# A change to a kernel

A Trainium2 kernel in Tile. Each change is traced through the code before it is run; then its result is given, and at the end why.

## The inputs

From the reference program:

~~~python
D_MODEL = 2048
BATCH = 1
SEQ = 256
DEPTH = 1
CHUNK = 64
Q_BLOCK = 128
EPS = 1e-6
DN_HEADS = 8
DN_DK = 128
DN_DV = 128
CONV_K = 4
FOX_HEADS = 8
FOX_DH = 128
DN_QK = DN_HEADS * DN_DK
DN_V = DN_HEADS * DN_DV
FOX_W = FOX_HEADS * FOX_DH
MIX_WIDTH = DN_V + FOX_W
CONV_CH = 2 * DN_QK + DN_V
IN_SIZES = (DN_QK, DN_QK, DN_V, DN_V, DN_HEADS, DN_HEADS, FOX_W, FOX_W, FOX_W, FOX_HEADS)
IN_WIDTH = 2 * DN_QK + 2 * DN_V + 2 * DN_HEADS + 3 * FOX_W + FOX_HEADS
N_GROUPS = 4
EXPERTS_PER_GROUP = 8
TOP_K = 2
D_EXPERT = 512
kernel_name = 'hybrid_deltanet_fox_hmoe_block'
_drawn_inputs = setup_inputs
def setup_inputs(seed: int = 0) -> dict:
    key = jax.random.key(seed)
    ks = jax.random.split(key, 24)
    f32 = jnp.float32
    L, D = DEPTH, D_MODEL
    nrm = lambda k_, shape, fan: jax.random.normal(k_, shape, f32) * (fan ** -0.5)
    dt = jax.random.uniform(ks[8], (L, DN_HEADS), f32, 0.001, 0.1)
    return {
        'x': jax.random.normal(ks[0], (BATCH, SEQ, D), f32),
        'c': jax.random.normal(ks[1], (BATCH, D), f32),
        'w_ada': nrm(ks[2], (L, D, 6 * D), D),
        'b_ada': 0.01 * jax.random.normal(ks[3], (L, 6 * D), f32),
        'norm1_g': 1.0 + 0.01 * jax.random.normal(ks[4], (L, D), f32),
        'w_in': nrm(ks[5], (L, D, IN_WIDTH), D),
        'conv_w': nrm(ks[6], (L, CONV_K, CONV_CH), CONV_K),
        'a_log': jnp.log(jax.random.uniform(ks[7], (L, DN_HEADS), f32, 1.0, 16.0)),
        'dt_bias': dt + jnp.log(-jnp.expm1(-dt)),
        'dn_onorm_g': 1.0 + 0.01 * jax.random.normal(ks[9], (L, DN_DV), f32),
        'fox_f_bias': jax.random.uniform(ks[10], (L, FOX_HEADS), f32, 1.0, 3.0),
        'w_out': nrm(ks[11], (L, MIX_WIDTH, D), MIX_WIDTH),
        'norm2_g': 1.0 + 0.01 * jax.random.normal(ks[12], (L, D), f32),
        'w_router_group': nrm(ks[13], (L, D, N_GROUPS), D),
        'b_router_group': 0.01 * jax.random.normal(ks[14], (L, N_GROUPS), f32),
        'w_router_expert': nrm(ks[15], (L, D, N_GROUPS * EXPERTS_PER_GROUP), D),
        'b_router_expert': 0.01 * jax.random.normal(ks[16], (L, N_GROUPS * EXPERTS_PER_GROUP), f32),
        'w1': nrm(ks[17], (L, N_GROUPS, EXPERTS_PER_GROUP, D, D_EXPERT), D),
        'w3': nrm(ks[18], (L, N_GROUPS, EXPERTS_PER_GROUP, D, D_EXPERT), D),
        'w2': nrm(ks[19], (L, N_GROUPS, EXPERTS_PER_GROUP, D_EXPERT, D), D_EXPERT),
        'final_g': 1.0 + 0.01 * jax.random.normal(ks[20], (D,), f32),
    }
def setup_inputs(seed=0):
    import zlib
    import numpy as np
    out = dict(_drawn_inputs(seed))
    spreads = {}
    factors = {'norm1_g': 3.947,
     'dn_onorm_g': 2.68,
     'norm2_g': 3.351,
     'b_router_group': 32.671,
     'b_router_expert': 3.198,
     'final_g': 32.804}
    for name, (base, spread) in spreads.items():
        noise = np.random.default_rng([zlib.crc32(name.encode()), seed]).standard_normal(out[name].shape)
        drawn = base * np.exp(spread * noise) if base else spread * noise
        out[name] = __import__('jax').numpy.asarray(drawn.astype(out[name].dtype))
    for name, factor in factors.items():
        out[name] = (out[name] * factor).astype(out[name].dtype)
    return out
~~~

## The kernel

This version passes the check below. Parts that the changes do not touch are left out, as marked.

~~~python
from contextlib import ExitStack
import concourse.bass as bass
import concourse.tile as tile
from concourse import mybir
from concourse._compat import with_exitstack
F32 = mybir.dt.float32
FR = mybir.dt.float32r
BF = mybir.dt.bfloat16
I32 = mybir.dt.int32
AF = mybir.ActivationFunctionType
OP = mybir.AluOpType
AX = mybir.AxisListType
PSUM = bass.MemoryType.PSUM
P = 128
D = 2048
T = 256
NJ = D // P
IN_W = 7192
ADA_W = 6 * D
NE = 32
DE = 512
EPS = 1e-6
BIG = 1.0e30
SLOTS = 64
RB = 9
RC = 8
GA = 1
WB = 5
LW1 = 2
# ... lines 30 to 35 stand in the diff
PN = 0
PD = 0
PH = 0
PC = 0
PF = 0
LP = (1024,)
NF = 2
AHEAD = 2
ADA_GAP = -23.0
C_LOAD = 1.28
C_ADA = 0.86
C_STEP = 2.7
C_HEAD = 0.27
NS = 10
KQ = 4
MAN = ''
MAN1 = 'PS'
YO = 4
YR = 3
C_INIT = 5.0
ORDER = (0, 1, 2, 3, 4, 5, 6)
JORD = (0, 1, 2, 3)
DB = 4
SY = 1
YD = 2
Y2 = 2
CB = 4
# ... lines 63 to 69 stand in the diff
CAP = SLOTS
O_QA, O_KA, O_VA, O_ZA, O_AB, O_QB, O_KB, O_VB, O_F = 0, 1024, 2048, 3072, 4096, 4112, 5136, 6160, 7184
EARLY_COLS = (O_KA, O_QA, O_VA, O_ZA, O_ZA + 512, O_VB, O_VB + 512)
# ... lines 73 to 79 stand in the diff
    f = np.arange(P)[None, :]
    k = np.zeros((P, C_W), np.float32)
    k[:, C_ID:C_ID + P] = p == f
    k[:, C_TRI:C_TRI + P] = f >= p
    k[:, C_STR:C_STR + P] = f > p
    k[:, C_NEG:C_NEG + P] = np.where(f < p, -BIG, 0.0)
    k[:, C_FOX:C_FOX + P] = np.where(f > p, -BIG, 0.0)
    k[:, C_FOX + 2 * P:C_FOX + 3 * P] = np.where(f > p, -BIG, 0.0)
    k[:, C_LEV:C_LEV + P] = p // 16 == f // 16
    for i in range(1, 3):
        b = 8 << i
        k[:, C_LEV + i * P:C_LEV + (i + 1) * P] = (p // (2 * b) == f // (2 * b)) & (p // b % 2 == 0) & (f // b % 2 == 1)
    c = np.arange(32)[None, :]
    k[:, C_STK:C_STK + 32] = p % 32 == c
# ... lines 94 to 97 left out
S_DT, S_AL, S_FB, S_RG, S_RE, S_DN, S_W = 0, 8, 16, 24, 28, 60, 188
@with_exitstack
def block_kernel(ctx: ExitStack, tc: tile.TileContext, x, w_mod, w_gate, w_in, w_ab, w_out, w_router, w1, w3, w2,
                 vecs, rows, small, consts, out, dbg=None):
# ... lines 102 to 106 left out
    cp = ctx.enter_context(tc.tile_pool(name="cp", bufs=1))
    V = cp.tile([P, V_W], F32, name="V")
    SM = cp.tile([P, S_W], F32, name="SM")
    KC = cp.tile([P, C_LATE], F32, name="KC")
    MOD = cp.tile([P, 3, 512], F32, name="MOD")
    nc.sync.dma_start(V, vecs)
    nc.scalar.dma_start(KC, consts[:, 0:C_LATE])
    ident = KC[:, C_ID:C_ID + P]
    strict = KC[:, C_STR:C_STR + P]
    ones = cp.tile([P, P], F32, name="ones")
    nc.vector.memset(ones, 1.0)
# ... lines 118 to 121 left out
    nc.gpsimd.memset(MOD, 0.0)
    hst = ExitStack()
    hpool = hst.enter_context(tc.tile_pool(name="hpool", bufs=1, side="right"))
    wst = ExitStack()
    fst = ExitStack()
    fr = fst.enter_context(tc.tile_pool(name="fr", bufs=1))
    fw = fst.enter_context(tc.tile_pool(name="fw", bufs=1))
    fm = fst.enter_context(tc.tile_pool(name="fm", bufs=1))
    ps_acc = wst.enter_context(tc.tile_pool(name="ps_acc", bufs=4, space=PSUM))
    ps_ada = wst.enter_context(tc.tile_pool(name="ps_ada", bufs=1, space=PSUM))
    front = ExitStack()
    ps_s = front.enter_context(tc.tile_pool(name="ps_s", bufs=3, space=PSUM))
    kp = front.enter_context(tc.tile_pool(name="kp", bufs=1))
    pst1 = ExitStack()
    p1 = pst1.enter_context(tc.tile_pool(name="p1", bufs=1))
    def slot(name, dt=F32):
# ... lines 138 to 152 stand in the diff
    nc.vector.scalar_tensor_tensor(sc_t, sc_t, 1.0, V[:, V_C:V_C + NJ], op0=OP.add, op1=OP.mult)
    nc.vector.tensor_scalar(sc_t, sc_t, 0.5, None, op0=OP.mult)
    cbc = p1.tile([P, NJ, 32], F32, name="cbc")
    nc.vector.tensor_copy(cbc, sc_t[:, :, None].to_broadcast([P, NJ, 32]))
    def rsq(dst, ss, scale, n, e=nhalf):
        nc.gpsimd.tensor_scalar(dst, ss, scale, EPS, op0=OP.mult, op1=OP.add)
        nc.gpsimd.tensor_tensor(dst, dst, e[:, :n], op=OP.pow)
    dummy = fw.tile([P, 1024], F32, name="dummy", tag="wL", bufs=3)
    ssx = cp.tile([P, 2], F32, name="ssx")
    ssp = cp.tile([P, 2, 2], F32, name="ssp")
    for t in range(2):
        for u in range(2):
            nc.scalar.activation(dummy, xq[t][u], AF.Square, accum_out=ssp[:, t, u:u + 1])
    nc.vector.tensor_reduce(ssx, ssp, axis=AX.X, op=OP.add)
    rx = cp.tile([P, 2], F32, name="rx")
    rsq(rx, ssx, 1.0 / D, 2)
    xT = [slot("xT").rearrange("p (j t) -> p j t", j=4) for _ in range(4)]
# ... lines 170 to 172 left out
    def x_transpose(j):
        pt = ps_s.tile([P, T], F32, name="pt", tag="s")
        for t in range(2):
            nc.tensor.transpose(pt[:, t * P:(t + 1) * P], xq[t][j // 8][:, j % 8 * P:(j % 8 + 1) * P], ident)
        nc.scalar.activation(xT[j // 4][:, j % 4], pt, AF.Copy)
    def ada_load(g, n, q):
        wt = p1.tile([P, 4, 512], F32, name="mt", tag="mt", bufs=R1)
        nc.sync.dma_start(wt, w_mod[g, n, q])
        return wt
    M1 = cp.tile([P, 2, NJ], F32, name="M1")
    hH = hpool.tile([P, NJ, T], FR, name="hH")
    hL = hpool.tile([P, NJ, T], FR, name="hL")
    def ada_dve(wt, acc, q):
        for i in range(4):
            j = 4 * q + i
            if j == 0:
                nc.vector.tensor_scalar(acc, wt[:, i], sc_t[:, j:j + 1], None, op0=OP.mult)
            else:
                nc.vector.scalar_tensor_tensor(acc, wt[:, i], sc_t[:, j:j + 1], acc, op0=OP.mult, op1=OP.add)
    def mod_T(n):
        ps = ps_ada.tile([P, 512], F32, name="ada", tag="ada")
        mrow = p1.tile([P, 512], F32, name="mrow", tag="mrow", bufs=2)
        arow = p1.tile([P, 512], F32, name="arow", tag="arow", bufs=2)
        for q in range(4):
            wt = ada_load(0, n, q)
            ada_dve(wt, arow, q)
            yield 1
            wt = ada_load(1, n, q)
            for i in range(4):
                nc.tensor.matmul(ps[32 * i:32 * i + 32], cbc[:, 4 * q + i, :], wt[:, i],
                                 start=q == 0, stop=q == 3, tile_position=(0, 32 * i))
            if q == 3:
                nc.scalar.activation(mrow, ps, AF.Copy)
                rows_1[n] = (mrow, arow)
            yield 1
    rows_1 = {}
    def mod_fin(n):
        src = rows_1[n]
        pt = ps_s.tile([P, 2, 4], F32, name="ptm", tag="s")
        for k, row, sel in ((1, src[0], kc(C_STK, 1)), (0, src[1], ones[:, 0:1])):
            for b in range(4):
                nc.tensor.matmul(pt[:, k, b:b + 1], row[:, b * P:(b + 1) * P], sel, start=True, stop=True)
        d = M1[:, :, 4 * n:4 * n + 4]
        nc.vector.tensor_tensor(d, pt, V[:, V_SH:V_SH + 32].rearrange("p (k j) -> p k j", k=2)[:, :, 4 * n:4 * n + 4],
                                op=OP.add)
        d = d[:, 1]
        nc.vector.scalar_tensor_tensor(d, d, 1.0, V[:, V_N1 + 4 * n:V_N1 + 4 * n + 4], op0=OP.add, op1=OP.mult)
        for j in range(4 * n, 4 * n + 4):
            hf = p1.tile([P, T], F32, name="hf", tag="hf", bufs=3)
            nc.scalar.activation(hf, xT[n][:, j - 4 * n], AF.Identity, scale=M1[:, 1, j:j + 1], bias=M1[:, 0, j:j + 1])
            nc.scalar.activation(hH[:, j], hf, AF.Copy)
            nc.vector.tensor_tensor(hL[:, j], hf, hH[:, j].bitcast(F32), op=OP.subtract)
    clock = [0.0, 0.0]
    mod_col = {2: 0, 4: 1, 3: 2, 5: 2}
    ada_todo = [(g, j) for g in (2, 4, 3, 5) for j in range(NJ)]
    ada_got = []
    ada_ps = []
    def ada_get():
        g, j = ada_todo.pop(0)
        wt = fp.tile([P, D], F32, name="at", tag="at", bufs=ARB)
# ... lines 233 to 249 stand in the diff
            (nc.scalar, nc.gpsimd, nc.sync)[PQ].dma_start(S2, m[0:P:32].rearrange("i (q j) -> i q j", j=NJ))
            (nc.scalar, nc.gpsimd, nc.sync)[PQ].dma_start(m[0:P:32], rows[:, 3])
        done.add(("ada", g))
    def ada_some(k):
        for _ in range(k):
            if ada_todo:
                ada_get()
            if len(ada_got) > ALAG or (ada_got and not ada_todo):
                ada_use()
    urgent, heads, active, lazy = [], [], [], []
    done = set()
    def early_(gen, off):
        while True:
            if off:
                with tc.high_priority(off):
                    r = next(gen, None)
            else:
                r = next(gen, None)
# ... lines 268 to 270 left out
    def pump():
        if urgent and next(urgent[0], None) is None:
            urgent.pop(0)
        while len(active) < NF:
# ... lines 275 to 278 left out
            active.append(ready[0][1])
        for _ in range(min(HP, len(active))):
            g = active.pop(0)
            r = next(g, None)
            if r is not None:
                active.append(g)
                clock[0] += r
        for g in list(lazy):
            if next(g, None) is None:
                lazy.remove(g)
# ... lines 289 to 292 left out
        while not all(k in done for k in keys):
# ... lines 294 to 301 left out
    def w_load():
        src, c0, j0 = w_todo.pop(0)
        raw = fr.tile([P, 2, 512], F32, name="wr", tag="wr", bufs=WB)
        clock[1] += C_LOAD
        nc.sync.dma_start(raw, src[c0, j0 // 2])
        w_raw.append((j0, raw))
    def w_next():
        while len(w_ready) <= AHEAD and (w_raw or w_todo):
# ... lines 310 to 314 left out
            nc.scalar.activation(H, rw, AF.Copy)
# ... lines 316 to 322 left out
            w_ready.append((j0, H, L))
        return w_ready.pop(0)
    def acc_pair(pool, tag):
        return [pool.tile([P, 512], F32, name="acc", tag=tag) for _ in range(2)]
# ... lines 327 to 331 left out
    def step(acc, form, lh, ll, first, last, before=None):
        acc = halves(acc, form)
        for _ in range(2):
            j0, H, L = w_next()
            clock[0] += C_STEP
            if before:
                before(j0)
            for a, (wt, hs) in enumerate(((H, lh), (H, ll), (L, lh))):
                for j in (j0, j0 + 1):
                    ht = hs[j // 4][:, j % 4]
                    st, sp_ = j == first and a == 0, j == last and a == 2
                    if form == "T":
                        for b in range(4):
                            nc.tensor.matmul(acc[b], wt[:, j - j0, b * P:(b + 1) * P], ht,
                                             start=st and b % 2 == 0, stop=sp_, skip_group_check=True)
                    else:
                        for t in range(2):
                            nc.tensor.matmul(acc[t], ht[:, t * P:(t + 1) * P], wt[:, j - j0], start=st, stop=sp_)
                if b_now[0] == 3:
                    ada_n()
                pump()
    def ada_n():
        while ada_todo and clock[1] + ADA_GAP < clock[0]:
# ... lines 355 to 361 stand in the diff
    def proj(form, lh=None, ll=None, before=None):
        acc = acc_pair(ps_acc, "acc")
        for q in range(4):
            step(acc, form, lh or hHb, ll or hLb, 0, NJ - 1, before)
            ada_n()
        if form == "T":
            return acc
        drain_urgent()
        return acc
    wab = p1.tile([P, NJ, 32], F32, name="wab")
    nc.gpsimd.memset(wab, 0.0)
    order = ExitStack()
    ET = mybir.EngineType
    EM = dict(P=ET.PE, D=ET.DVE, A=ET.Activation, G=ET.Pool, S=ET.SP)
    if MAN1:
        order.enter_context(tc.manual_schedule(engines={EM[k] for k in MAN1}))
    acc_k = acc_pair(ps_acc, "acc")
    rot = [acc_pair(ps_acc, "acc"), acc_pair(ps_s, "s")]
    spill = {}
    def spilled(name, c, b, acc):
        form = "T" if c < 3 else "B"
        step(acc, form, hHb, hLb, 4 * b, 4 * b + 3)
        if b == 0:
            spill[name] = slot("spill")
        for u in range(2):
            sl = spill[name][:, u * 512:(u + 1) * 512]
            if b == 0:
                nc.scalar.activation(sl, acc[u], AF.Copy)
# ... lines 390 to 401 stand in the diff
        for c in range(7):
            for _ in range(MP[c]):
                next(m)
            if c == 6:
                mod_fin(b + 1)
            if c == 0:
                step(acc_k, "T", hHb, hLb, 0, NJ - 1)
            else:
# ... lines 410 to 416 stand in the diff
    if ms:
        order2.enter_context(tc.manual_schedule(engines=ms))
    b_now[0] = 3
    gp = ps_s.tile([P, T], F32, name="gp", tag="s")
    for j in range(NJ):
        i = j % 4
        for hi, hp in enumerate((hH, hL)):
            nc.tensor.matmul(gp[32 * i:32 * i + 32], wab[:, j], hp[:, j].bitcast(F32),
                             start=j < 4 and hi == 0, stop=j >= NJ - 4 and hi == 1, tile_position=(0, 32 * i))
    gs = kp.tile([P, T], F32, name="gs")
    nc.scalar.activation(gs, gp, AF.Copy)
    pst1.close()
    fp = front.enter_context(tc.tile_pool(name="fp", bufs=1, reuse_waits="tile"))
# ... lines 430 to 444 left out
    nc.scalar.activation(pick, ident[0:32, 0:8], AF.Copy)
    def row_bcast(ps, hd, c0, n, stop):
        for a, g in enumerate((growH, growL)):
            nc.tensor.matmul(ps, pick[:, hd:hd + 1].to_broadcast([32, P]), g[:, c0:c0 + n], start=a == 0,
                             stop=stop and a == 1, skip_group_check=True)
    s_count = [0]
    def s_tile(shape, name):
        s_count[0] += 1
        if s_count[0] % 4 == 0 and SA:
            return ps_ada.tile(shape, F32, name=name, tag="ada")
        return ps_s.tile(shape, F32, name=name, tag="s")
    def gates():
# ... lines 457 to 464 left out
        for t in range(2):
            nc.vector.tensor_tensor(W[:, t, 0:8], G[:, t, 0:8], SM[:, S_DT:S_DT + 8], op=OP.add)
            nc.vector.tensor_tensor(W[:, t, 8:16], G[:, t, 16:24], SM[:, S_FB:S_FB + 8], op=OP.add)
        nc.vector.tensor_scalar(W[:, :, 8:16], W[:, :, 8:16], -1.0, None, op0=OP.mult)
        nc.vector.tensor_scalar(dnh, SM[:, S_DN:S_DN + P], 0.5, None, op0=OP.mult)
# ... lines 470 to 474 left out
        nc.scalar.activation(al, SM[:, S_AL:S_AL + 8], AF.Exp)
        nc.scalar.activation(eb, G[:, :, 8:16], AF.Exp, scale=-1.0)
        nc.scalar.activation(E1, W, AF.Abs)
        nc.scalar.activation(E1, E1, AF.Exp, scale=-1.0)
# ... lines 479 to 492 left out
        for _ in range(8):
            yield 1
        pg = s_tile([P, 2, 2, 32], "pg")
        for t in range(2):
            nc.tensor.matmul(pg[:, 0, t], triu, gl[:, t], start=True, stop=True)
            nc.tensor.matmul(pg[:, 1, t], ones, gl[:, t], start=True, stop=True)
# ... lines 499 to 501 left out
        pr = s_tile([P, 2, T], "pr")
        for t in range(2):
            nc.tensor.matmul(pr[0:32, 0, t * P:(t + 1) * P], gl[:, t], triu, start=True, stop=True)
        nc.tensor.matmul(pr[0:32, 1, 0:P], lf[:, 0], triu, start=True, stop=True)
        nc.tensor.matmul(pr[0:32, 1, P:], lf[:, 0], ones, start=True, stop=False)
        nc.tensor.matmul(pr[0:32, 1, P:], lf[:, 1], triu, start=False, stop=True)
        for c0, src in ((0, pr[0:32, 0]), (256, pr[0:32, 1, 0:P]), (384, pr[0:32, 1])):
            n = src.shape[-1]
            nc.scalar.activation(growH[:, c0:c0 + n], src, AF.Copy)
            nc.vector.tensor_tensor(growL[:, c0:c0 + n], src, growH[:, c0:c0 + n].bitcast(F32), op=OP.subtract)
        done.add("gates")
        yield 1
    def head_data(name, w, bufs):
        return fp.tile([P, w, T], F32, name=name, tag=name, bufs=bufs)
    def conv_silu(ps, blk, dst):
        acc = dst
        cw = V[:, V_CW:V_CW + 96]
        nc.scalar.activation(acc, ps, AF.Copy, scale=cw[:, 72 + blk:73 + blk])
        for s in range(1, 4):
            tap = (3 - s) * 24 + blk
            nc.vector.scalar_tensor_tensor(acc[:, s:], ps[:, :T - s], cw[:, tap:tap + 1], acc[:, s:],
                                           op0=OP.mult, op1=OP.add)
        th = fp.tile([P, T], F32, name="cth", tag="cth", bufs=CB)
        nc.scalar.activation(th, acc, AF.Tanh, scale=0.5)
        nc.vector.scalar_tensor_tensor(dst, th, 1.0, acc, op0=OP.add, op1=OP.mult)
    live = {"kq": 0, "dec": 0, "vT": 0, "ev": 0}
# ... lines 528 to 536 left out
    def evac(acc, scale=1.0):
# ... lines 538 to 558 left out
    def z_gen(gr):
        for t in range(2):
            g = spill[f"z{gr}"][:, t * 512:(t + 1) * 512].rearrange("p (h d) -> p h d", h=4)
            gz[gr, t] = g
            for u in range(2):
                zs = g[:, 2 * u:2 * u + 2]
                th = fp.tile([P, 2, P], F32, name="zth", tag="cth", bufs=CB)
# ... lines 566 to 570 left out
    def dn_group(gr):
# ... lines 572 to 576 left out
        def norms():
            yield from wait_for("gates", ("kq", gr, 0), ("kq", gr, 1))
            for h in range(4):
                pt = s_tile([P, 2, 2, P], "ptk")
# ... lines 581 to 610 left out
    def dn_pre(gr, br2s):
# ... lines 612 to 655 left out
        for _ in range(YD):
# ... lines 657 to 667 left out
        for i in (1, 0):
            n = 3 - i
            r = 17 * i + 1
            xs = Xd[:, :, 16 * (i + 1):64].rearrange("p q (k c) -> p q c k", c=16)[:, :, i + 1:4]
# ... lines 672 to 688 left out
        for _ in range(Y2):
# ... lines 690 to 692 left out
    def dn_head(gr, hd, vs, sqs, sq2, hx):
# ... lines 694 to 699 left out
        pt = s_tile([P, 2, P], "ptm2")
# ... lines 701 to 703 left out
        nc.scalar.activation(Mt, pt, AF.Copy, scale=-1.0)
# ... lines 705 to 760 left out
        on = fp.tile([P, 2, P], F32, name="on", tag="on", bufs=2)
# ... lines 762 to 767 left out
        for _ in range(YO):
# ... lines 769 to 771 left out
        for _ in range(YO):
# ... lines 773 to 806 left out
        for _ in range(YF):
# ... lines 808 to 840 left out
    for c in ORDER:
        acc = proj("T")
# ... lines 843 to 855 left out
    xp = ctx.enter_context(tc.tile_pool(name="xp", bufs=1, side="right", reuse_waits="tile"))
    X2 = xp.tile([P, 2, D], F32, name="X2")
# ... lines 858 to 861 left out
    cof = xp.tile([P, 2, NE], F32, name="cof")
# ... lines 863 to 867 left out
    acc = proj("B", mixH, mixL, flush)
# ... lines 869 to 872 left out
    hq = ctx.enter_context(tc.tile_pool(name="hq", bufs=1, side="right", reuse_waits="tile"))
    h2p = hq.tile([P, 2, NJ, P], F32, name="h2p")
    ring2 = ctx.enter_context(tc.tile_pool(name="ring2", bufs=RB, side="right", reuse_waits="tile"))
    lst = ExitStack()
    wp = lst.enter_context(tc.tile_pool(name="wp", bufs=1, side="right", reuse_waits="tile"))
    ps_w = lst.enter_context(tc.tile_pool(name="ps_w", bufs=1, space=PSUM, reuse_waits="tile"))
    wqs = ExitStack()
    wq = wqs.enter_context(tc.tile_pool(name="wq", bufs=1, reuse_waits="tile"))
# ... lines 881 to 897 left out
    def mix_out(n, acc, g1b, G2b):
        xg = [wq.tile([P, 512], F32, name="xg", tag="xg", bufs=2) for _ in range(2)]
        for t in range(2):
            xs = X2[:, t, n * 512:(n + 1) * 512]
# ... lines 902 to 908 left out
        for _ in range(OY):
            yield 1
        for k2 in range(2):
            pt = ps_w.tile([P, 2, T], F32, name="ptr", tag="w", bufs=2)
# ... lines 913 to 919 left out
            for a in range(2):
                m = 4 * n + 2 * k2 + a
                nc.tensor.matmul(pre[64 * a:64 * a + 36], WR[:, m], xt[:, a], start=m < 2, stop=m >= NJ - 2,
                                 tile_position=(0, 64 * a))
            yield 1
    for n in range(4):
        g1b = bcast(wq.tile([P, 512], F32, name="g1b", tag="g1b", bufs=2), MOD[:, 0], n)
        G2b = bcast(wq.tile([P, 512], F32, name="G2b", tag="G2b", bufs=2), MOD[:, 1], n)
        if n:
            acc = proj("B", mixH, mixL)
        urgent.append(mix_out(n, acc, g1b, G2b))
        if n == 1:
            pc = ps_w.tile([P, 2, 64], F32, name="pc", tag="w", bufs=2)
            for j in range(NJ):
                nc.tensor.matmul(pc[0:1, 0, 0:36], S2[:, j:j + 1], WP[:, j], start=j == 0, stop=j == NJ - 1)
            cr = wp.tile([1, 36], F32, name="cr")
            nc.scalar.activation(cr, pc[0:1, 0, 0:36], AF.Copy)
            nc.tensor.matmul(pc[:, 1, 0:36], ones[0:1], cr, start=True, stop=True)
            con = wp.tile([P, 36], F32, name="con")
            nc.vector.tensor_tensor(con, pc[:, 1, 0:36], SM[:, S_RG:S_RG + 36], op=OP.add)
    nc.scalar.dma_start(MOD[0:P:32, 1], rows[:, 5])
    while lazy or urgent:
# ... lines 942 to 945 left out
    ring3 = est.enter_context(tc.tile_pool(name="ring3", bufs=RC, reuse_waits="tile"))
    ep = est.enter_context(tc.tile_pool(name="ep", bufs=1, reuse_waits="tile"))
    r2 = xp.tile([P, 2], F32, name="r2")
    nc.vector.tensor_reduce(r2, sp, axis=AX.X, op=OP.add)
    rsq(r2, r2, 1.0 / D, 2)
    R = wp.tile([P, 2, 36], F32, name="R")
    nc.scalar.activation(rs[0:36], pre[0:36], AF.Copy)
# ... lines 953 to 956 left out
    for t in range(2):
        nc.vector.scalar_tensor_tensor(R[:, t], rq[:, t], r2[:, t:t + 1], con, op0=OP.mult, op1=OP.add)
    dump("X2", X2)
    dump("h2p", h2p)
    dump("R", R)
    def col(name, n=1, dt=F32):
        return ep.tile([P, 2, n], dt, name=name)
    def first_max(v, n, name):
        mx = col("mx" + name)
        nc.vector.tensor_reduce(mx, v, axis=AX.X, op=OP.max)
        c = col("c" + name, n)
        nc.vector.tensor_tensor(c, v, mx.to_broadcast([P, 2, n]), op=OP.is_ge)
        nc.vector.scalar_tensor_tensor(c, c, -100.0, KC[:, None, C_IO:C_IO + n].to_broadcast([P, 2, n]),
                                       op0=OP.mult, op1=OP.add)
        mi = col("mi" + name)
        nc.vector.tensor_reduce(mi, c, axis=AX.X, op=OP.min)
        nc.vector.tensor_tensor(c, c, mi.to_broadcast([P, 2, n]), op=OP.is_equal)
# ... lines 974 to 976 left out
    eg = col("eg", 4)
    nc.vector.tensor_tensor(eg, GLv, mxg.to_broadcast([P, 2, 4]), op=OP.subtract)
    nc.scalar.activation(eg, eg, AF.Exp)
    pgr = col("pgr")
    nc.vector.tensor_reduce(pgr, eg, axis=AX.X, op=OP.add)
    el4 = ep.tile([P, 2, 4, 8], F32, name="el4")
    ohb = ohg[:, :, :, None].to_broadcast([P, 2, 4, 8])
    nc.vector.tensor_tensor(el4, R[:, :, 4:36].rearrange("p t (g e) -> p t g e", g=4), ohb, op=OP.mult)
    el = col("el", 8)
    nc.vector.tensor_reduce(el, el4.rearrange("p t g e -> p t e g"), axis=AX.X, op=OP.add)
    mx1, oh1 = first_max(el, 8, "a")
    el2 = col("el2", 8)
    nc.vector.scalar_tensor_tensor(el2, oh1, -BIG, el, op0=OP.mult, op1=OP.add)
    mx2, oh2 = first_max(el2, 8, "b")
    ed = col("ed")
    nc.vector.tensor_tensor(ed, mx2, mx1, op=OP.subtract)
    nc.scalar.activation(ed, ed, AF.Exp)
    sw = col("sw")
# ... lines 995 to 997 left out
    sel8 = col("sel8", 8)
    nc.vector.tensor_tensor(sel8, oh1, oh2, op=OP.add)
    sel = ep.tile([P, 2, 4, 8], F32, name="sel")
    nc.vector.tensor_tensor(sel, ohb, sel8[:, :, None, :].to_broadcast([P, 2, 4, 8]), op=OP.mult)
    pk = ps_w.tile([P, 3, NE], F32, name="pk", tag="w", bufs=2)
    sels = sel.rearrange("p t g e -> p t (g e)")
    nc.tensor.matmul(pk[:, 0], strict, sels[:, 0], start=True, stop=True)
    nc.tensor.matmul(pk[:, 1], ones, sels[:, 0], start=True, stop=False)
    nc.tensor.matmul(pk[:, 1], strict, sels[:, 1], start=False, stop=True)
    nc.tensor.matmul(pk[:, 2], ones, sels[:, 0], start=True, stop=False)
    nc.tensor.matmul(pk[:, 2], ones, sels[:, 1], start=False, stop=True)
    nc.vector.tensor_tensor(oh1, oh1, sw.to_broadcast([P, 2, 8]), op=OP.mult)
    nc.vector.tensor_tensor(oh2, oh2, ed.to_broadcast([P, 2, 8]), op=OP.mult)
    nc.vector.tensor_tensor(oh1, oh1, oh2, op=OP.add)
    nc.vector.tensor_tensor(comb.rearrange("p t (g e) -> p t g e", g=4), ohb,
                            oh1[:, :, None, :].to_broadcast([P, 2, 4, 8]), op=OP.mult)
    okm = col("okm", NE)
    nc.vector.tensor_scalar(okm, pk[:, 0:2], float(CAP), None, op0=OP.is_lt)
    nc.vector.tensor_tensor(cof, comb, okm, op=OP.mult)
    nc.vector.tensor_tensor(cof, comb, cof, op=OP.subtract)
    nc.vector.tensor_tensor(okm, okm, sels, op=OP.mult)
    nc.vector.scalar_tensor_tensor(posm, pk[:, 0:2], 1.0, okm, op0=OP.add, op1=OP.mult)
    nc.vector.tensor_scalar(posm, posm, -1.0, None, op0=OP.add)
    mc = ep.tile([P, 1], F32, name="mc")
    nc.vector.tensor_reduce(mc, pk[:, 2], axis=AX.X, op=OP.max)
    nc.vector.tensor_copy(cnt, mc)
    dump("comb", comb)
    dump("posm", posm)
    lst.close()
    wst.close()
    sf = xp.tile([P, 2, 4], F32, name="sf")
    ps_h = est.enter_context(tc.tile_pool(name="ps_h", bufs=2, space=PSUM, reuse_waits="tile"))
    ps_o = est.enter_context(tc.tile_pool(name="ps_o", bufs=4, space=PSUM, reuse_waits="tile"))
    ps_g = est.enter_context(tc.tile_pool(name="ps_g", bufs=2, space=PSUM, reuse_waits="tile"))
    ring_n = [0]
# ... lines 1033 to 1043 stand in the diff
    w1_r = w1.rearrange("e (p j) f -> e p j f", j=NJ)
    w3_r = w3.rearrange("e (p j) f -> e p j f", j=NJ)
    w2_r = w2.rearrange("e (c p) d -> e p c d", p=P)
# ... lines 1047 to 1101 stand in the diff
        nc.vector.tensor_tensor(oh, iota[:, None, None, :].to_broadcast([P, 2, 2, SLOTS]),
                                posm[:, :, e0:e0 + 2, None].to_broadcast([P, 2, 2, SLOTS]), op=OP.is_equal)
        ohr = ep.tile([P, 2, 2, SLOTS], F32, name="ohr", tag="ohr", bufs=1)
        nc.vector.tensor_tensor(ohr.rearrange("p t a s -> p t (a s)"), oh.rearrange("p t a s -> p t (a s)"),
                                r2[:, :, None].to_broadcast([P, 2, 2 * SLOTS]), op=OP.mult)
        ohw = ep.tile([P, 2, 2, SLOTS], F32, name="ohw", tag="ohw", bufs=2)
        nc.vector.tensor_tensor(ohw, oh, comb[:, :, e0:e0 + 2, None].to_broadcast([P, 2, 2, SLOTS]), op=OP.mult)
        return ohr, ohw
    def gather(ohr, heT, j4):
        pg_ = ps_g.tile([P, 4, P], F32, name="pgt", tag="g")
        for jj in range(4):
            for t in range(2):
                nc.tensor.matmul(pg_[:, jj], h2p[:, t, 4 * j4 + jj], ohr[:, t], start=t == 0, stop=t == 1)
        nc.vector.tensor_tensor(heT[:, 4 * j4:4 * j4 + 4], pg_,
                                S2[:, 4 * j4:4 * j4 + 4, None].to_broadcast([P, 4, P]), op=OP.add)
    def he_tile():
        return ep.tile([P, NJ, P], F32, name="heT", tag="heT", bufs=2)
    def up(pr, heT, first=None):
        e0 = 2 * pr
        h1 = ps_h.tile([P, 512], F32, name="h1", tag="h")
        h3 = ps_h.tile([P, 512], F32, name="h3", tag="h")
        for q in range(4):
            if first and q < 3:
                gather(first, heT, q + 1)
            for hx, wr in ((h1, w1_r), (h3, w3_r)):
                wt = []
                for i in range(2):
                    tl = ring2_tile().rearrange("p (j f) -> p j f", j=4)
                    nc.sync.dma_start(tl, wr[e0 + i, :, 4 * q:4 * q + 4])
                    wt.append(tl)
                for jj in range(4):
                    j = 4 * q + jj
                    for i in range(2):
                        nc.tensor.matmul(hx[64 * i:64 * i + 64], heT[:, j, 64 * i:64 * i + 64], wt[i][:, jj],
                                         start=j == 0, stop=j == NJ - 1, tile_position=(0, 64 * i))
        th = ep.tile([P, 512], F32, name="eth", tag="eth", bufs=1)
        nc.scalar.activation(th, h1, AF.Tanh, scale=0.5)
        nc.vector.scalar_tensor_tensor(th, th, 1.0, h1, op0=OP.add, op1=OP.mult)
        nc.vector.scalar_tensor_tensor(th, th, 0.5, h3, op0=OP.mult, op1=OP.mult)
        return th
    def turn(th, ohw):
        pt = ps_g.tile([P, 4, P], F32, name="pht", tag="g")
        for c in range(4):
            nc.tensor.transpose(pt[:, c], th[:, c * P:(c + 1) * P], ident)
        hT = ep.tile([P, 4, P], F32, name="hidT", tag="hidT", bufs=1)
        nc.scalar.activation(hT, pt, AF.Copy)
        pw = ps_g.tile([P, 2, P], F32, name="pwt", tag="g")
        for t in range(2):
            nc.tensor.transpose(pw[:, t], ohw[:, t].rearrange("p a b -> p (a b)"), ident)
        ow = ep.tile([P, 2, P], F32, name="ow", tag="ow", bufs=1)
# ... lines 1152 to 1158 stand in the diff
    gather(route[0], heT, 0)
    for pr in range(NE // 2):
        e0 = 2 * pr
        last = pr == NE // 2 - 1
        th = up(pr, heT, None if pr else route[0])
        if not last:
            coming = routes(pr + 1)
            heT = he_tile()
            for j4 in range(4):
                gather(coming[0], heT, j4)
        else:
            w2t = [ring2.tile([P, 2048], F32, name="r2t", tag="r2t").rearrange("p (c f) -> p c f", c=4)
                   for _ in range(8)]
            for n in range(4):
                for cs in (slice(0, 2), slice(2, 4)):
                    for i in range(2):
# ... lines 1175 to 1181 stand in the diff
            route = coming
        po = [ps_o.tile([P, 512], F32, name="po", tag="o") for _ in range(4)]
        ob = ep.tile([P, D], F32, name="ob", tag="ob", bufs=1)
        def scatter(t, n):
            py = ps_g.tile([P, 512], F32, name="py", tag="g")
            nc.tensor.matmul(py, ow[:, t], ob[:, n * 512:(n + 1) * 512], start=True, stop=True)
            xs = X2[:, t, n * 512:(n + 1) * 512]
            nc.vector.tensor_tensor(xs, xs, py, op=OP.add)
            return xs
        def scale_out(n):
            nc.vector.tensor_tensor(ob[:, n * 512:(n + 1) * 512], po[n], g2b[n], op=OP.mult)
        if not last:
            for c in range(4):
                wt = []
                for i in range(2):
                    tl = ring2_tile()
                    nc.sync.dma_start(tl, w2_r[e0 + i, :, c])
                    wt.append(tl)
                for n in range(4):
                    for i in range(2):
                        nc.tensor.matmul(po[n][64 * i:64 * i + 64], hT[:, c, 64 * i:64 * i + 64],
                                         wt[i][:, n * 512:(n + 1) * 512], start=c == 0, stop=c == 3,
                                         tile_position=(0, 64 * i))
            if pr == 0:
                g2t = ep.tile([P, 2048], F32, name="g2b", tag="g2b", bufs=1)
                g2b += [bcast(g2t[:, n * 512:(n + 1) * 512], MOD[:, 2], n) for n in range(4)]
            for n in range(4):
                scale_out(n)
# ... lines 1210 to 1215 stand in the diff
                    for i in range(2):
                        nc.tensor.matmul(po[n][64 * i:64 * i + 64], hT[:, c, 64 * i:64 * i + 64], w2t[2 * n + i][:, c],
                                         start=c == 0, stop=c == 3, tile_position=(0, 64 * i))
                scale_out(n)
                for t in range(2):
                    xs = scatter(t, n)
                    sqf = ep.tile([P, 512], F32, name="sqf", tag="eth", bufs=1)
                    nc.scalar.activation(sqf, xs, AF.Square, accum_out=sf[:, t, n:n + 1])
                    if n < 3:
                        nc.gpsimd.tensor_tensor(xs, xs, fgb[n], op=OP.mult)
    rf = xp.tile([P, 2], F32, name="rf")
    nc.vector.tensor_reduce(rf, sf, axis=AX.X, op=OP.add)
    rsq(rf, rf, 1.0 / D, 2)
    for t in range(2):
        for n in range(4):
            xs = X2[:, t, n * 512:(n + 1) * 512]
            if n == 3:
                nc.vector.scalar_tensor_tensor(xs, xs, rf[:, t:t + 1], fgb[n], op0=OP.mult, op1=OP.mult)
            elif n % 2:
                nc.vector.tensor_scalar(xs, xs, rf[:, t:t + 1], None, op0=OP.mult)
            else:
                nc.scalar.activation(xs, xs, AF.Copy, scale=rf[:, t:t + 1])
            if n % 2:
                nc.sync.dma_start(out[0, t * P:(t + 1) * P, (n - 1) * 512:(n + 1) * 512],
                                  X2[:, t, (n - 1) * 512:(n + 1) * 512])
    order3.close()
    est.close()
_OUTS = [((1, 256, 2048), 'float32')]
def host_layout(inp):
# ... lines 1245 to 1247 left out
    vecs = np.concatenate([g['c'].reshape(NJ, P).T, g['norm1_g'].reshape(NJ, P).T,
                           g['conv_w'].reshape(4 * 24, P).T, b6[0].T, b6[1].T], axis=1)
    r6 = g['b_ada'].reshape(6, 4, 512)
    rows = np.stack([r6[2], r6[4], r6[3], r6[5], g['norm2_g'].reshape(4, 512), g['final_g'].reshape(4, 512)], axis=1)
    small = np.concatenate([g[n].reshape(-1) for n in ('dt_bias', 'a_log', 'fox_f_bias', 'b_router_group',
                                                       'b_router_expert', 'dn_onorm_g')])
    ada = g['w_ada'][0].reshape(NJ, P, 6, D)
    w_mod = ada[:, :, 0:2].reshape(4, 4, P, 2, 4, 512).transpose(3, 4, 0, 2, 1, 5)
    w_gate = ada[:, :, 2:6].transpose(2, 0, 1, 3)
    wi = g['w_in'][0].reshape(NJ // 2, 2, P, IN_W)
    w_in = np.stack([wi[:, :, :, c:c + 512].transpose(0, 2, 1, 3) for c in EARLY_COLS + LATE_COLS])
    w_ab = np.concatenate([wi[:, :, :, O_AB:O_AB + 16], wi[:, :, :, O_F:O_F + 8]], axis=3)
    w_ab = w_ab.transpose(2, 0, 1, 3).reshape(P, NJ, 24)
    w_out = g['w_out'][0].reshape(NJ // 2, 2, P, 4, 512).transpose(3, 0, 2, 1, 4)
    wr = np.concatenate([g['w_router_group'][0], g['w_router_expert'][0]], axis=1)
    return {
        'x': g['x'][0], 'w_mod': w_mod, 'w_gate': w_gate, 'w_in': w_in, 'w_ab': w_ab, 'w_out': w_out, 'w_router': np.stack([wr.reshape(NJ, P, 36).transpose(1, 0, 2), wr.reshape(P, NJ, 36)], axis=1),
        'w1': g['w1'].reshape(NE, D, DE), 'w3': g['w3'].reshape(NE, D, DE), 'w2': g['w2'].reshape(NE, DE, D),
        'vecs': vecs, 'rows': rows, 'small': small, 'consts': shape_constants(),
    }
def kernel(**inputs):
# ... lines 1269 to 1275 left out
    for name, a in host_layout(inputs).items():
        a = _np.ascontiguousarray(a)
        arrays[f"in_{name}_dram"] = a
        args.append(nc.dram_tensor(f"in_{name}_dram", a.shape, _mybir.dt.from_np(a.dtype), kind="ExternalInput").ap())
    for i, (shape, dtype) in enumerate(_OUTS):
        dt = _mybir.dt.from_np(_np.dtype(dtype))
        args.append(nc.dram_tensor(f"out_{i}_dram", shape, dt, kind="ExternalOutput").ap())
# ... lines 1283 to 1286 left out
~~~

## The check

Each version is built for the chip and then run in the instruction-level simulator with its race detector on. The run must end, and the outputs must be finite and agree with the reference within bounds. A version can fail by a data race, a semaphore race, a deadlock, NaN or inf, wrong values, a read of memory that it has not written, or a refusal by the build. The simulator fills memory that was never written with NaN and refuses most reads of bytes that still belong to an earlier tile. Tile gives a tile its slot at its first write; tiles of one tag take their slots in the order in which the code first writes them, while other ready work may be reordered; a deadlock over slots is found when the kernel is built.

## Change 1, to the kernel above

~~~diff
--- before.py
+++ after.py
@@ -30,6 +30,7 @@
 MP = (2, 2, 1, 1, 1, 1, 0)
 ARB = 3
 ALAG = 2
+AY = 4
 R1 = 4
 PQ = 2
 PG = 0
@@ -63,7 +64,7 @@
 HP = 1
 DQ = 0
 EV = 4
-OVP = 8
+OVP = 2
 SA = 0
 YF = 3
 OY = 4
@@ -73,7 +74,7 @@
 LATE_COLS = (O_KA + 512, O_QA + 512, O_VA + 512, O_QB, O_KB, O_QB + 512, O_KB + 512)
 N_EARLY = len(EARLY_COLS)
 C_ID, C_STR, C_IO, C_STK, C_TRI, C_NEG, C_FOX, C_LEV = 0, 128, 256, 320, 352, 480, 608, 992
-C_LATE, C_W = 320, 992 + 3 * 128
+C_LATE, C_W = 352, 992 + 3 * 128
 def shape_constants():
     import numpy as np
     p = np.arange(P)[:, None]
@@ -138,15 +139,18 @@
         return fm.tile([P, 1024], dt, name=name, tag="s4", bufs=NS)
     K = kp.tile([P, C_W - C_LATE], F32, name="K")
     def kc(c0, n):
+        if c0 < C_LATE:
+            return KC[:, c0:c0 + n]
         return K[:, c0 - C_LATE:c0 - C_LATE + n]
     triu = kc(C_TRI, P)
     xq = [[slot("xq") for u in range(2)] for t in range(2)]
     for t in range(2):
         for u in range(2):
             nc.scalar.dma_start(xq[t][u], x[t * P:(t + 1) * P, u * 1024:(u + 1) * 1024])
-    nc.scalar.dma_start(K, consts[:, C_LATE:])
-    nc.scalar.dma_start(SM, small.partition_broadcast(P))
-    nc.scalar.dma_start(MOD[0:P:32], rows[:, 0:3])
+    def late_loads():
+        nc.sync.dma_start(K, consts[:, C_LATE:])
+        nc.sync.dma_start(SM, small.partition_broadcast(P))
+        nc.sync.dma_start(MOD[0:P:32], rows[:, 0:3])
     S2 = cp.tile([P, NJ], F32, name="S2")
     sc_t = cp.tile([P, NJ], F32, name="sc_t")
     nc.scalar.activation(sc_t, V[:, V_C:V_C + NJ], AF.Tanh, scale=0.5)
@@ -233,17 +237,29 @@
         clock[1] += 2 * C_LOAD
         nc.sync.dma_start(wt, w_gate[g - 2, j])
         ada_got.append((g, j, wt))
+    def ada_strips(ps, col, wt, start, stop):
+        for n in range(4):
+            nc.tensor.matmul(ps[32 * n:32 * n + 32], col.to_broadcast([P, 32]), wt[:, n * 512:n * 512 + 512],
+                             start=start, stop=stop, tile_position=(0, 32 * n))
+        clock[0] += C_ADA
     def ada_use():
         g, j, wt = ada_got.pop(0)
         if j == 0:
-            ada_ps[:] = [ps_ada.tile([P, 512], F32, name="ada2", tag="ada")]
-        ps = ada_ps[0]
-        for n in range(4):
-            nc.tensor.matmul(ps[32 * n:32 * n + 32], sc_t[:, j:j + 1].to_broadcast([P, 32]), wt[:, n * 512:n * 512 + 512],
-                             start=j == 0, stop=j == NJ - 1, tile_position=(0, 32 * n))
-        clock[0] += C_ADA
-        if j < NJ - 1:
-            return
+            ada_ps[:] = [ps_ada.tile([P, 512], F32, name="ada2", tag="ada"),
+                         fp.tile([P, D], F32, name="aacc", tag="aacc", bufs=1)]
+        ps, acc = ada_ps
+        if j % 2 == 0:
+            ada_strips(ps, sc_t[:, j:j + 1], wt, j == 0, False)
+        elif j == 1:
+            nc.vector.tensor_scalar(acc, wt, sc_t[:, j:j + 1], None, op0=OP.mult)
+        else:
+            nc.vector.scalar_tensor_tensor(acc, wt, sc_t[:, j:j + 1], acc, op0=OP.mult, op1=OP.add)
+        if j == NJ - 1:
+            lazy.append(ada_sum(g, ps, acc))
+    def ada_sum(g, ps, acc):
+        for _ in range(AY):
+            yield 1
+        ada_strips(ps, ones[:, 0:1], acc, False, True)
         m = MOD[:, mod_col[g]]
         nc.vector.tensor_tensor(m, ps, m, op=OP.add)
         if g == 3:
@@ -355,7 +371,8 @@
             ada_some(1)
     def ada_finish(g):
         while ("ada", g) not in done:
-            ada_some(1)
+            if ada_got:
+                ada_some(1)
             pump()
     hHb = [hH[:, 4 * b:4 * b + 4] for b in range(4)]
     hLb = [hL[:, 4 * b:4 * b + 4] for b in range(4)]
@@ -390,12 +407,16 @@
             else:
                 nc.vector.tensor_tensor(sl, sl, acc[u], op=OP.add)
     early = ("k", "q", "v", "z0", "z1", "vb0", "vb1")
-    for _ in mod_T(0):
-        pass
-    for j in range(NJ):
-        x_transpose(j)
+    m = mod_T(0)
+    for q in range(4):
+        next(m)
+        next(m)
+        if q in (1, 2):
+            for j in range(8 * q - 8, 8 * q):
+                x_transpose(j)
     mod_fin(0)
     n_rot = 0
+    late_loads()
     for b in range(3):
         b_now[0] = b
         m = mod_T(b + 1)
@@ -410,7 +431,7 @@
                 spilled(early[c], c, b, rot[n_rot % 2])
                 n_rot += 1
         if b == 1:
-            nc.scalar.dma_start(wab[:, :, 0:24], w_ab)
+            nc.sync.dma_start(wab[:, :, 0:24], w_ab)
     order.close()
     order2 = ExitStack()
     ms = {EM[k] for k in MAN}
@@ -1033,11 +1054,10 @@
     def ring2_tile():
         n = ring_n[0]
         ring_n[0] += 1
-        if RB + RC <= n < RB + RC + 3:
-            tag, bufs = (("heT", 2), ("ob", 1), ("g2b", 1))[n - RB - RC]
-            return ep.tile([P, 2048], F32, name="r4t", tag=tag, bufs=bufs)
+        if RB + RC <= n < RB + RC + 2:
+            return ep.tile([P, 2048], F32, name="r4t", tag=("ob", "g2b")[n - RB - RC], bufs=1)
         if n >= RB + RC:
-            n -= 3
+            n -= 2
         if n % (RB + RC) >= RB:
             return ring3.tile([P, 2048], F32, name="r3t", tag="r3t")
         return ring2.tile([P, 2048], F32, name="r2t", tag="r2t")
@@ -1047,55 +1067,49 @@
     iota = KC[:, C_IO:C_IO + SLOTS]
     def overflow():
         most = nc.values_load(cnt[0:1, 0:1], min_val=0, max_val=T)
-        with tc.If(most > CAP):
-            dr = ep.tile([P, 2, P], F32, name="dr", tag="oh", bufs=1)
+        with tc.If(most > CAP, preferred_fallthrough_block=False):
             for t in range(2):
-                nc.vector.tensor_scalar(dr[:, t], ident, r2[:, t:t + 1], None, op0=OP.mult)
-            hv = [ep.tile([P, 8, T], F32, name="hv", tag="heT", bufs=2) for _ in range(2)]
-            for j in range(0, NJ, 2):
-                pt = ps_g.tile([P, 2, T], F32, name="pth", tag="g")
-                for a in range(2):
-                    for t in range(2):
-                        nc.tensor.matmul(pt[:, a, t * P:(t + 1) * P], h2p[:, t, j + a], dr[:, t], start=True, stop=True)
-                nc.vector.tensor_tensor(hv[j // 8][:, j % 8:j % 8 + 2], pt,
-                                        S2[:, j:j + 2, None].to_broadcast([P, 2, T]), op=OP.add)
-            with tc.For_i(0, NE, 1) as e:
-                hp = [[ps_o.tile([P, 512], F32, name="hx", tag="o") for t in range(2)] for m in range(2)]
-                for m, wr in enumerate((w1_r, w3_r)):
-                    for q in range(4):
-                        tl = ring3.tile([P, 2048], F32, name="r3t", tag="r3t").rearrange("p (j f) -> p j f", j=4)
-                        nc.sync.dma_start(tl, wr[bass.ds(e, 1), :, 4 * q:4 * q + 4].rearrange("o p j f -> p (o j) f"))
-                        for jj in range(4):
-                            j = 4 * q + jj
-                            for t in range(2):
-                                nc.tensor.matmul(hp[m][t], hv[j // 8][:, j % 8, t * P:(t + 1) * P], tl[:, jj],
-                                                 start=j == 0, stop=j == NJ - 1)
-                hT = ep.tile([P, 4, T], F32, name="vhT", tag="ob", bufs=1)
-                for t in range(2):
-                    th = ep.tile([P, 512], F32, name="vth", tag="eth", bufs=1)
-                    nc.scalar.activation(th, hp[0][t], AF.Tanh, scale=0.5)
-                    nc.vector.scalar_tensor_tensor(th, th, 1.0, hp[0][t], op0=OP.add, op1=OP.mult)
-                    nc.vector.scalar_tensor_tensor(th, th, 0.5, hp[1][t], op0=OP.mult, op1=OP.mult)
-                    nc.vector.tensor_scalar(th, th, cof[:, t, bass.ds(e, 1)], None, op0=OP.mult)
-                    pt = ps_g.tile([P, 4, P], F32, name="vpt", tag="g")
-                    for c in range(4):
-                        nc.tensor.transpose(pt[:, c], th[:, c * P:(c + 1) * P], ident)
-                    nc.scalar.activation(hT[:, :, t * P:(t + 1) * P], pt, AF.Copy)
-                wt = []
-                for c in range(4):
-                    tl = ring3.tile([P, 2048], F32, name="r3t", tag="r3t").rearrange("p (o d) -> p o d", o=1)
-                    nc.sync.dma_start(tl, w2_r[bass.ds(e, 1), :, c].rearrange("o p d -> p o d"))
-                    wt.append(tl)
+                overflow_half(t)
+    def overflow_half(t):
+        dr = ep.tile([P, P], F32, name="dr", tag="oh", bufs=1)
+        nc.vector.tensor_scalar(dr, ident, r2[:, t:t + 1], None, op0=OP.mult)
+        hv = ep.tile([P, NJ, P], F32, name="hv", tag="heT", bufs=2)
+        for j4 in range(4):
+            pt = ps_g.tile([P, 4, P], F32, name="pth", tag="g")
+            for a in range(4):
+                nc.tensor.matmul(pt[:, a], h2p[:, t, 4 * j4 + a], dr, start=True, stop=True)
+            nc.vector.tensor_tensor(hv[:, 4 * j4:4 * j4 + 4], pt,
+                                    S2[:, 4 * j4:4 * j4 + 4, None].to_broadcast([P, 4, P]), op=OP.add)
+        with tc.For_i(0, NE, 1) as e:
+            hp = [ps_o.tile([P, 512], F32, name="hx", tag="o") for m in range(2)]
+            for m, wr in enumerate((w1_r, w3_r)):
+                for q in range(4):
+                    tl = ep.tile([P, 4, 512], F32, name="vw", tag="ob", bufs=1)
+                    nc.gpsimd.dma_start(tl, wr[bass.ds(e, 1), :, 4 * q:4 * q + 4].rearrange("o p j f -> p (o j) f"))
+                    for jj in range(4):
+                        j = 4 * q + jj
+                        nc.tensor.matmul(hp[m], hv[:, j], tl[:, jj], start=j == 0, stop=j == NJ - 1)
+            hT = ep.tile([P, 4, P], F32, name="vhT", tag="hidT", bufs=1)
+            th = ep.tile([P, 512], F32, name="vth", tag="eth", bufs=1)
+            nc.scalar.activation(th, hp[0], AF.Tanh, scale=0.5)
+            nc.vector.scalar_tensor_tensor(th, th, 1.0, hp[0], op0=OP.add, op1=OP.mult)
+            nc.vector.scalar_tensor_tensor(th, th, 0.5, hp[1], op0=OP.mult, op1=OP.mult)
+            nc.vector.tensor_scalar(th, th, cof[:, t, bass.ds(e, 1)], None, op0=OP.mult)
+            pt = ps_g.tile([P, 4, P], F32, name="vpt", tag="g")
+            for c in range(4):
+                nc.tensor.transpose(pt[:, c], th[:, c * P:(c + 1) * P], ident)
+            nc.scalar.activation(hT, pt, AF.Copy)
+            py = [ps_o.tile([P, 512], F32, name="vpy", tag="o") for n in range(4)]
+            for c in range(4):
+                tl = ep.tile([P, 1, 2048], F32, name="vw", tag="ob", bufs=1)
+                nc.gpsimd.dma_start(tl, w2_r[bass.ds(e, 1), :, c].rearrange("o p d -> p o d"))
                 for n in range(4):
-                    for t in range(2):
-                        py = ps_g.tile([P, 512], F32, name="vpy", tag="g")
-                        for c in range(4):
-                            nc.tensor.matmul(py, hT[:, c, t * P:(t + 1) * P], wt[c][:, 0, n * 512:(n + 1) * 512],
-                                             start=c == 0, stop=c == 3)
-                        vy = ep.tile([P, 512], F32, name="vy", tag="eth", bufs=1)
-                        nc.vector.tensor_tensor(vy, py, g2b[n], op=OP.mult)
-                        xs = X2[:, t, n * 512:(n + 1) * 512]
-                        nc.vector.tensor_tensor(xs, xs, vy, op=OP.add)
+                    nc.tensor.matmul(py[n], hT[:, c], tl[:, 0, n * 512:(n + 1) * 512], start=c == 0, stop=c == 3)
+            for n in range(4):
+                vy = ep.tile([P, 512], F32, name="vy", tag="eth", bufs=1)
+                nc.vector.tensor_tensor(vy, py[n], g2b[n], op=OP.mult)
+                xs = X2[:, t, n * 512:(n + 1) * 512]
+                nc.vector.tensor_tensor(xs, xs, vy, op=OP.add)
     def routes(pr):
         e0 = 2 * pr
         oh = ep.tile([P, 2, 2, SLOTS], F32, name="oh", tag="oh", bufs=1)
@@ -1152,7 +1166,7 @@
         nc.scalar.activation(ow, pw, AF.Copy)
         return hT, ow
     order3 = ExitStack()
-    order3.enter_context(tc.manual_schedule(engines={ET.PE, ET.SP}))
+    pass
     g2b = []
     route = routes(0)
     heT = he_tile()
@@ -1175,7 +1189,6 @@
                         nc.sync.dma_start(w2t[2 * n + i][:, cs], w2_r[e0 + i, :, cs, n * 512:(n + 1) * 512])
         hT, ow = turn(th, route[1])
         if last:
-            overflow()
             fgt = ep.tile([P, 2048], F32, name="fgb", tag="heT", bufs=2)
             fgb = [bcast(fgt[:, n * 512:(n + 1) * 512], MOD[:, 1], n) for n in range(4)]
         else:
@@ -1210,6 +1223,8 @@
             for t in range(2):
                 for n in range(4):
                     scatter(t, n)
+            if pr == OVP:
+                overflow()
         else:
             for n in range(4):
                 for c in range(4):
~~~

### Trace

1. The hunks, in order.
- `AY = 4`: new delay, read by `ada_sum`.
- `OVP` 8 to 2: pair after which `overflow()` is traced.
- `C_LATE` 320 to 352: `KC` gains the `C_STK` columns, `K` shrinks.
- `kc` picks `KC` or `K`; the `K`, `SM`, `MOD` loads move into `late_loads` on `nc.sync`.
- `ada_use`: even j on TensorE into `ps` (tag "ada"), odd j on VectorE into new `aacc` (pool `fp`, [128, 2048] fp32, bufs=1); the end of a gate moves into the lazy generator `ada_sum`.
- `ada_finish`: `ada_some(1)` only `if ada_got`.
- `mod_T(0)` interleaved with `x_transpose`; `late_loads()` after `mod_fin(0)`.
- `wab` load moves to `nc.sync`.
- `ring2_tile`: "heT" no longer borrowed.
- `overflow`: split by token half; weights in tag "ob" through GpSimd; `py` in tag "o".
- `manual_schedule` of `order3` removed.
- `overflow()` moves from the last pair to `pr == OVP`.

2. Constants. `kc(C_STK, 1)` has c0 = 320 < 352, so it reads `KC[:, 320:321]`, loaded by `consts[:, 0:C_LATE]`. `C_TRI` = 352 gives `K[:, 0:128]`. Is `K`, `SM` or `MOD` read before `late_loads()`? `mod_fin(0)` reads `KC`, `V`, `xT`; `gates` comes later. `nc.gpsimd.memset(MOD, 0.0)` still precedes the row load. Lines 102 to 106 and 170 to 172 are left out. The printed readers all follow the loads.

3. Interleaved `mod_T(0)`. It yields 2 times per q, 8 in all, and 8 `next` calls are made; `rows_1[n]` is set before the eighth yield. q = 1 transposes j 0..7, q = 2 transposes j 8..15. All 16 precede `mod_fin(0)`. `pt` is in `ps_s`, the open group in `ps_ada`: different tiles, different banks.

4. Arithmetic of one gate. Even j accumulate `sc[j]ᵀ·w_j`, `start` at j = 0, each strip in its own quadrant. j = 1 writes all of `acc`, j = 3..15 add. `ada_strips(ps, ones[:, 0:1], acc, False, True)` sums `acc` over partitions onto set bits. All 16 terms are present. Operands are fp32 SBUF starting at partition 0.

5. Overlap of two gates. Before, the read `tensor_tensor(m, ps, m)` followed j = 15 at once. Now it follows 4 yields, so the fifth `pump()` after the append runs it (`for g in list(lazy): next(g)`). Meanwhile `ada_use` may take j = 0 of the next gate and create new `ada2` and `aacc` tiles in tags with one slot each. Is the next gate traced within those five pumps? `ada_n` runs `ada_some(1)` while `clock[1] - 23 < clock[0]`. Each call adds 2.56 to `clock[1]` and at most 0.86 to `clock[0]`. A `step` half adds 2.7 to `clock[0]` against 1.28 for its load, and holds three pumps. So about one use occurs per half step, more with head yields, and five pumps span nearly two half steps. With `ALAG = 2`, j = 0 and 1 of the next gate are already in `ada_got`. j = 0 of gate 4 is very likely traced before `ada_sum(2)`.

6. Does that order deadlock? The new `ada2` needs the slot at its first write, the j = 0 matmul. The old tile is released after its last accessors, the `ada_sum` strips and the add. Those depend on `acc` (j = 15 complete), `ones` and `MOD`, none on the new tile. A fixed TensorE order would close the cycle, but `order.close()` ends the 'PS' manual schedule before this phase and `MAN = ''` leaves `ms` empty. Other ready work may be reordered, so the strips go first. The same holds for `aacc`: gate 4's j = 1 write waits for the strips only. The "at" slots of gate 4 (3 of them) stay held meanwhile, and `ada_sum` needs no new slot. The accessors of old and new tiles are bound by the `ps, acc` arguments, so values do not mix. No cycle follows from these lines.

7. Termination of tracing. `ada_finish(g)` skips `ada_some` when `ada_got` is empty. While `ada_todo` is non-empty, `ada_got` stays at 2 after each call, since a use needs more than 2. It drains only once `ada_todo` is empty, and then `pump()` advances `ada_sum` to `done.add`. It could spin only if called before any `ada_get`; the calls are left out. Another question: are `S2` and `MOD` read in trace order before the delayed `ada_sum`? `ada_finish` waits on `done`, set at the end of `ada_sum`. The callers in lines 843 to 897 are left out. Gate 3 loads `rows[:, 3]` into column 2 inside its `ada_sum`, at least 16 uses before gate 5 adds there; `lazy` keeps append order.

8. SBUF. `aacc` adds 2048 × 4 = 8192 bytes per partition to `fp`; `cp` gains 128 bytes, `kp` loses 128. The other `fp` tags are left out, so no total can be formed. This is real growth in a tightly packed phase and stays open. In the expert phase `vw` is 8 KiB like `ob`, `hv` 8 KiB like `heT`, `vhT` 2 KiB like `hidT`.

9. `ring2_tile`. n = 0..8 ring2, 9..16 ring3, 17 "ob", 18 "g2b", 19 maps to 17 mod 17 = 0, ring2. Pair 0 takes 16 in `up`, then n = 16, 17 (c = 0), 18, 19 (c = 1). The tile `ob` is first written in `scale_out`, after the c = 0 matmuls release n = 17; `g2t` after n = 18.

10. Slots at the `tc.If` after pair 2. "heT" has 2 slots: pair 2's tile is finished, pair 3's is live across the block, so `hv` takes the one free slot; this is why the halves are split. The second `hv` follows the first loop. "oh", "eth", "hidT", "ob" of pair 2 have only earlier readers; `ohw` of pair 3 is in a tag the block does not use. "o" has 4 slots: `hp` takes 2, `py[0]`, `py[1]` the others, `py[2]`, `py[3]` wait for `hp`, whose readers build `th` and precede `hT`. `vw` with one slot serialises load and four matmuls; for c = 0 all four `py` are obtainable. "g": `pth`, `vpt` rotate in 2 slots. Prefetched ring tiles are untouched by the block.

11. Operands in the block. `pt[:, a]` are four single matmuls with start and stop in one bank, nothing accumulates. `g2b`, `cof`, `r2`, `S2`, `cnt` are written earlier. The GpSimd DMA is a plain fp32 DRAM to SBUF copy with a dynamic expert index; the Trainium skill, "DMA: Bandwidth & Descriptors", allows direct DMAs from that queue. `preferred_fallthrough_block` is a new keyword whose definition is not printed. Adding into `X2` after pair 2 is before the final norm, so the sum is unchanged whether or not the branch runs.

12. Removed `manual_schedule`. It fixed order only; the data waits are Tile's. `order3.close()` on an empty stack is harmless.

13. Weighing. No printed line gives a certain fault. Open risks: SBUF growth of 8 KiB, a slot deadlock at build around the one-slot "ada" and "aacc" tags or the `If`, the new keyword. The riskiest new access is the next gate's first write to `ada2`; `MAN = ''` leaves TensorE free to run the `ada_sum` strips first, which closes it. The forecast is a pass, with moderate confidence.

Verdict before the run: it passes the check (chance of passing: 57 in 100).

### Result

The version passed the check.

## Why change 1 passed

A near version deadlocked:

~~~text
DeadlockException: Deadlock detected!
Tile hv_7157 (needed by I-7154, BassTileConditionalBlock from kernel.py::1070) is waiting for a slot of tag 'heT' of pool 'ep' (bufs=2); only 1 of that tag's slots is held (by heT_7006), but this control-flow block can't start until as many are free as its body uses.
Tile r2t_7605 (needed by I-7606, InstDMACopy from kernel.py::1211) is waiting for a slot of tag 'r2t' (without tag= or offset=, a tile's tag is its name) of pool 'ring2' (bufs=9); all of that tag's slots are held by r2t_7439, r2t_7441, r2t_7451, r2t_7453, r2t_7463, r2t_7465, r2t_7475, r2t_7525, r2t_7603.
[cut]
~~~

From that version to this one:

~~~diff
--- before.py
+++ after.py
@@ -1167,5 +1167,5 @@
         return hT, ow
     order3 = ExitStack()
-    order3.enter_context(tc.manual_schedule(engines={ET.PE}))
+    pass
     g2b = []
     route = routes(0)
~~~

The weak place is the `tc.If` that `if pr == OVP: overflow()` traces after pair 2. The rule comes from the message: a control-flow block cannot start until as many slots of a tag are free as its body uses.

The body creates `hv` once per half, two tiles in "heT" (bufs=2). One slot is held by `heT_7006`, likely pair 3's tile, filled by `gather(coming[0], heT, j4)`. Its readers are the matmuls of `up` for pair 3, which are traced after the block.

With `manual_schedule(engines={ET.PE})`, those matmuls stay behind the block on TensorE. The block waits for the slot, and the slot waits for those matmuls. The full 'r2t' ring (9 of 9) is likely a consequence: prefetched weights wait for the same matmuls.

The `pass` in place of that line keeps it right. Tile may move `up` of pair 3 ahead of the block. Its matmuls need only `ps_h` and ring tiles, which the body does not use, so both slots come free.

The earlier kernel kept the manual schedule and also had two `hv` tiles. It called `overflow()` in the last pair, after `up`, with no further gather, so both "heT" tiles were finished. No run shows whether the branch was taken. The chip was not run.

The trace in hindsight. The pass was reached by a wrong cause at the `If`.

Step 10 is false: "`hv` takes the one free slot". One free slot of two did not start the block; it needs both. Pair 3's tile therefore could not stay "live across the block", and the split into halves still takes two slots. Its "oh … of pair 2" is pair 3's tile, from `routes(pr + 1)`.

Step 12 held the deciding line but dismissed it as "order only". That order is what deadlocked the near version. Step 13 therefore ranked `ada2` as riskiest.

Steps 2 and 7 rested on left-out lines. Step 7's "at least 16 uses" is also false: gate 5 has 16 uses in all, and by step 5 its j = 0 is likely traced before gate 3's `ada_sum`, so about 15 remain; the order of `lazy` still keeps it right. Step 10 guessed the builder's slot rule.

The result settles the 8192 bytes of `aacc`, the one-slot "ada" and "aacc" tags, and `preferred_fallthrough_block`.

To carry over. When a `tc.If` moves into the middle of a pipelined loop, count the slots its body uses per tag against the slots free at entry. For each tile live across the block whose slot the body needs, check that no manual schedule pins its readers behind the block.
